# A change to a kernel

A Trainium2 kernel in raw Bass. Each change is traced through the code before it is run; then its result is given, and at the end why.

## The inputs

From the reference program:

~~~python
D_MODEL = 1024
BATCH = 1
SEQ = 1024
DEPTH = 2
CONV_WIDTH = D_MODEL // 2
CONV_HEADS = 8
CONV_K = 3
POOL_WIDTH = D_MODEL // 2
POOL_WINDOWS = (2, 4, 8, 16)
POOL_GROUPS = len(POOL_WINDOWS)
POOL_GROUP_DIM = POOL_WIDTH // POOL_GROUPS
MIX_WIDTH = CONV_WIDTH + POOL_WIDTH
IN_COLS = 4 * CONV_WIDTH + 2 * POOL_WIDTH
NORM_EPS = 1e-6
DEPTH_2 = 1
CHUNK = 64
Q_BLOCK = 128
GMLP_BLOCK = 128
A_GROUPS = 4
A_GDIM = 64
A_WIDTH = A_GROUPS * A_GDIM
B_HEADS = 4
B_QK_DIM = 64
B_V_DIM = 2 * B_QK_DIM
B_WIDTH = B_HEADS * B_V_DIM
C_HEADS = 4
C_HEAD_DIM = 64
C_WIDTH = C_HEADS * C_HEAD_DIM
IDX_HEADS = 8
IDX_DIM = 32
TOPK_MAX = 256
MIX_WIDTH_2 = A_WIDTH + B_WIDTH + C_WIDTH
FFN_HIDDEN = -(-8 * D_MODEL // (3 * 256)) * 256
OFF_A_U = 0
OFF_A_V = OFF_A_U + A_WIDTH
OFF_B_Q = OFF_A_V + A_WIDTH
OFF_B_K = OFF_B_Q + B_HEADS * 2 * B_QK_DIM
OFF_B_V = OFF_B_K + B_HEADS * 2 * B_QK_DIM
OFF_C_Q = OFF_B_V + B_WIDTH
OFF_C_K = OFF_C_Q + C_WIDTH
OFF_C_V = OFF_C_K + C_WIDTH
def setup_inputs(seed=0):
    out = dict(first_inputs(seed))
    for name, value in second_inputs(seed + 1).items():
        if name != "x":
            out[name + "_2"] = value
    return out
def setup_inputs(seed=0):
    import zlib
    import numpy as np
    out = dict(_drawn_inputs(seed))
    spreads = {}
    factors = {'gmlp_b_s_2': 3.404,
     'gmlp_ln_g_2': 7.49,
     'gmlp_ln_b_2': 37.571,
     'lam_q1_2': 4.993,
     'lam_k1_2': 3.666,
     'lam_k2_2': 3.278,
     'diff_subln_g_2': 5.303,
     'ln1_b_2': 2.675,
     'ln2_b_2': 2.84}
    for name, (base, spread) in spreads.items():
        noise = np.random.default_rng([zlib.crc32(name.encode()), seed]).standard_normal(out[name].shape)
        drawn = base * np.exp(spread * noise) if base else spread * noise
        out[name] = jnp.asarray(drawn.astype(out[name].dtype))
    for name, factor in factors.items():
        out[name] = (out[name] * factor).astype(out[name].dtype)
    return out
~~~

## The kernel

This version passes the check below. Parts that the changes do not touch are left out, as marked.

~~~python
import math
from contextlib import ExitStack, contextmanager
import concourse.bass as bass
from concourse import mybir
FP32 = mybir.dt.float32
FP32R = mybir.dt.float32r
INT32 = mybir.dt.int32
BF16 = mybir.dt.bfloat16
ALU = mybir.AluOpType
ACT = mybir.ActivationFunctionType
AX = mybir.AxisListType
P = 128
D = 1024
T = 1024
KT = D // P
TT = T // P
HALF = 512
# ... lines 18 to 33 left out
BH, BQK, BV = 4, 64, 128
CH, CD = 4, 64
IH, ID = 8, 32
TOPK = 256
# ... lines 38 to 65 left out
SEL0 = TOPK // P
N_TS = TT - SEL0
N_SEL = sum(i + 1 for i in range(SEL0, TT))
# ... lines 69 to 74 left out
EARLY_SEL = (SEL0, SEL0 + 1)
# ... lines 76 to 78 left out
def sel_at(i):
    return P * sum(j + 1 for j in range(SEL0, i))
N_PROJ = 14
S_AU, S_BQ, S_BK, S_CQ, S_CK = 0, 2, 6, 10, 12
S_VW, S_IQ, S_IK, S_LN, S_SPARE, S_SPARE2 = 2, 10, 12, 10, 12, 13
N_UNITS = 14
ITEMS = BH + CH // 2
# ... lines 86 to 95 left out
    at = sum(BITS_IN_V) + sum(k for n_, k in BITS_IN_UNIT.items() if n_ < n)
# ... lines 97 to 102 left out
N_ITEMS = TT * ITEMS
PPS = [(item, a, w) for item in range(N_ITEMS) for a, w in pieces(P * (item // ITEMS + 1))]
def pairs_of(item):
    return [q for q in range(len(PPS)) if PPS[q][0] == item]
# ... lines 107 to 115 left out
class Tally:
    def __init__(self, eng, sem, start=0):
        self.eng, self.sem, self.n, self.off = eng, sem, start, 0
    def did(self, instruction):
        instruction.then_inc(self.sem, 1)
        self.n += 1
        self.eng.wait_ge(self.sem, self.n + self.off)
    def did_behind(self, instruction):
        instruction.then_inc(self.sem, 1)
        self.n += 1
        self.eng.wait_ge(self.sem, self.n - 1 + self.off)
    def catch_up(self):
        self.eng.wait_ge(self.sem, self.n + self.off)
# ... lines 129 to 137 left out
        tally.n, tally.off = start + per * count, 0
def build(nc, x, c, w_ada, b_ada, g_pre, w_in, w_conv, w_pool, pool_scale, w_out, g_post,
# ... lines 140 to 151 left out
    with ExitStack() as ctx:
        def sb(name, shape, dt=FP32):
            return ctx.enter_context(nc.sbuf_tensor(name, shape, dt))
        def sem(name):
            return ctx.enter_context(nc.semaphore(name))
        with ExitStack() as inner:
            act_hi = inner.enter_context(nc.sbuf_tensor("act_hi", [P, KT, T], FP32R))
# ... lines 159 to 163 left out
        prob = [[act_region[:, r + m, :] for m in range(2)] for r in (2, 4, KT + 2)]
# ... lines 165 to 183 left out
        with over() as t:
            w_raw = [t(f"w_raw{s}", [P, KT, P]) for s in range(2)]
            w_hi = [t(f"w_hi{s}", [P, KT, P], FP32R) for s in range(2)]
            w_lo = [t(f"w_lo{s}", [P, KT, P], FP32R) for s in range(2)]
# ... lines 188 to 216 left out
        with over() as t:
# ... lines 218 to 221 left out
            proj = t("proj", [P, N_PROJ, T])
        with over() as t:
            t("under_score", [P, TT, T])
            sel_bias = t("sel_bias", [P, N_SEL * P], FP32R)
# ... lines 226 to 273 left out
        one_id = sb("one_id", [P, P], FP32R)
# ... lines 275 to 287 left out
        neg_max = sb("neg_max", [P, 3, 2, 2])
        q_scale = sb("q_scale", [P, 2])
        o_ss = sb("o_ss", [P, TT, BH])
        den = sb("den", [P, N_ITEMS, 2])
# ... lines 292 to 303 left out
        bank = [ctx.enter_context(nc.psum_tensor(f"pair{i}", [P, T], FP32)) for i in range(4)]
# ... lines 305 to 363 left out
        (x_kept, iq_copied, ik_copied, iwT_done, iw_ready, score_mm, relu_done, score_added, p3_copied,
         vw_hi_done, vw_lo_done, vc_done, vc_copied, pool_lo, gm_loaded, wsT_done, wsT_copied, v_normed,
         ln_var, ln_rstd, gm_done, mix_ready, dist_ready, logits_done, ttr_done, exp_done, attn_ready,
         pT_done, pT_copied, pv_done, ob_taken, c_taken, ob_sum, ob_sq, ob_var, ob_rstd, sel_done) = (sem(n) for n in (
# ... lines 368 to 391 left out
        bits_done, cand_ready, signs_done = sem("bits_done"), sem("cand_ready"), sem("signs_done")
# ... lines 393 to 400 left out
        def keys(i):
            return P * (i + 1)
# ... lines 403 to 470 left out
        LATE_SLOT = [0, 1, 2, 3, 4, 5, 0, 1, 2, 3, 4, 5, 2, 3, 4, 2, 0, 1, 2, 3, 4, 5, 0, 1]
# ... lines 472 to 534 left out
        def _(sp):
# ... lines 536 to 560 left out
            def load_late(l, m):
                s_, t = divmod(KT + m, KT)
                layer, third = divmod(ADA_EARLY + s_, 3)
                if LATE_SLOT[m] in LATE_SLOT[:m]:
                    last = max(i for i in range(m) if LATE_SLOT[i] == LATE_SLOT[m])
                    sp.wait_ge(late_used, KT + last + 1)
# ... lines 567 to 644 left out
            sp.wait_ge(pv_done, group(N_ITEMS, 0))
# ... lines 646 to 846 left out
        def _(act):
# ... lines 848 to 868 left out
            for t in range(TT):
                act.wait_ge(x_tile[t], 16)
                A(x_junk[t], yT[:, t, :], ACT.Square, accum_out=rstd_col[:, t:t + 1]).then_inc(x_squared, 1)
# ... lines 872 to 875 left out
            def hi_at(u):
                act.wait_ge(unit_done, 1 + u)
                act.wait_ge(raw_loaded[u % 2], 16 * (u // 2 + 1))
                A(w_hi[u % 2][:], w_raw[u % 2][:], ACT.Copy).then_inc(hi_ready, 1)
            def hi_next(base, j, per, r):
# ... lines 881 to 883 left out
                A(w_hi[s_][:], w_raw[s_][:], ACT.Copy).then_inc(hi_ready, 1)
# ... lines 885 to 887 left out
            def in_hi(l, a, ks):
                for k in ks:
                    act.wait_ge(t_ready, (2 * l + a) * KT + k + 1)
                    A(act_hi[:, k, half(a)], yT[:, k, half(a)], ACT.Identity, bias=mod[:, l, k:k + 1]).then_inc(s_hi, 1)
            def y_hi(l, a, ks):
                for k in ks:
                    A(act_hi[:, k, half(a)], yT[:, k, half(a)], ACT.Copy).then_inc(s_hi, 1)
# ... lines 895 to 900 left out
            def x_hi(a, ks):
                for k in ks:
                    x_updated(1, a, k)
                    A(act_hi[:, k, half(a)], xT[:, k, half(a)], ACT.Copy).then_inc(s_hi, 1)
# ... lines 905 to 1008 left out
            def out1_hi(l, n):
                act.wait_ge(*b_done.at(MS * last_of(l) + (4, 6)[n]))
                act.wait_ge(raw_loaded[n], 16 * (u_out(l) // 2 + 1))
                A(w_hi[n][:], w_raw[n][:], ACT.Copy).then_inc(hi_ready, 1)
            def y1_hi(l, n):
# ... lines 1014 to 1019 left out
                A(act_hi[:, k, half(0)], yT[:, k, half(0)], ACT.Copy).then_inc(s_hi, 1)
# ... lines 1021 to 1066 left out
            for r, row in enumerate((scale_row, shift_row)):
# ... lines 1068 to 1070 left out
                A(w_hi[r][:], w_raw[r][:], ACT.Copy).then_inc(hi_ready, 1)
                if r == 0:
                    act.wait_ge(par_ready, 2)
                    A(lam[:], lam[:], ACT.Exp).then_inc(lam_exp, 1)
            act.wait_ge(mod_ready, 1)
            in_hi(0, 0, range(KT))
            for l in range(LAYERS):
# ... lines 1078 to 1102 left out
                for q, r in enumerate(HALF_ORDER[1]):
# ... lines 1104 to 1151 left out
            for g in range(4):
                A(proj[32 * g:32 * g + 32, S_IK, :], bank[2][0:32, :], ACT.Copy).then_inc(ik_copied, 1)
            hi_next(U_IDX, 0, 2, 1)
            A(proj[:, S_IQ, :], bank[0][:], ACT.Copy).then_inc(iq_copied, 1)
            act.wait_ge(unit_done, 1 + U_IDX + 2 + 2)
            A(proj[:, S_IQ + 1, :], bank[1][:], ACT.Copy).then_inc(iq_copied, 1)
            act.wait_ge(raw_loaded[U_PROJ % 2 ^ 1], 16 * ((U_PROJ + 1) // 2 + 1))
            A(w_hi[(U_PROJ + 1) % 2][:], w_raw[(U_PROJ + 1) % 2][:], ACT.Copy).then_inc(hi_ready, 1)
# ... lines 1160 to 1175 left out
            def unit_hi(n):
                u = U_PROJ + n
                act.wait_ge(unit_done, 1 + u)
                act.wait_ge(raw_loaded[u % 2], 16 * (u // 2 + 1))
                A(w_hi[u % 2][:], w_raw[u % 2][:], ACT.Copy).then_inc(hi_ready, 1)
            two_signs = proj[:, S_SPARE, :].bitcast(BF16)
            sign_out = {3: junk[:].bitcast(BF16)[:, 0:keys(3)], 5: two_signs[:, 0:keys(5)],
                        6: two_signs[:, keys(5):keys(5) + keys(6)]}
            def bit_signs(s_):
                act.wait_ge(cand_ready, s_ + 1)
                for i in SIGN_TILES:
                    q = column(i)
                    A(sign_out[i], score[:, sel_at(i):sel_at(i) + keys(i)], ACT.Sign,
                      bias=f32(cand[:, q:q + 1]), accum_out=cnt[:, q:q + 1]).then_inc(signs_done, 1)
            for r in range(2):
                v_hi(1, r)
                unit_hi(2 + r)
                A(proj[:, S_AU + r, :], bank[(3, 0)[r]][:], ACT.Gelu_apprx_tanh).then_inc(p3_copied, 1)
# ... lines 1194 to 1198 left out
                A(av_nat[:, t, :], o[:, 0:A_W], ACT.Gelu_apprx_tanh).then_inc(vc_copied, 1)
                A(cv_nat[:, t, :], o[:, A_W:HALF], ACT.Copy).then_inc(vc_copied, 1)
                for s_ in bits_in_v(t):
                    bit_signs(s_)
            act.wait_ge(wsT_done, 1)
            A(wsT, bank[2][:, 0:AG * P].rearrange("p (g t) -> p g t", g=AG), ACT.Copy).then_inc(wsT_copied, 1)
            act.wait_ge(dist_iota, 1)
# ... lines 1206 to 1215 stand in the diff
                    A(ln_stat[:, 1], ln_stat[:, 1], ACT.Sqrt).then_inc(ln_rstd, 1)
                if n == N_UNITS - 3:
                    act.wait_ge(mix_ready, MIX_CHUNKS)
                if n == N_UNITS - 1:
# ... lines 1220 to 1226 stand in the diff
                    A(proj[:, UNIT_SLOT[n], :], o, ACT.Copy, scale=q_scale[:, n - 10:n - 9]).then_inc(p3_copied, 1)
                else:
# ... lines 1229 to 1243 stand in the diff
                act.wait_ge(pT_done, g + 1)
# ... lines 1245 to 1256 stand in the diff
                        act.wait_ge(ob_sum, i)
                    A(junk[:], bank[3][:, 0:HALF], ACT.Square).then_inc(ob_sq, 1)
                    A(o_nat(i), bank[3][:, 0:HALF].rearrange("p (a c) -> p a c", a=2), ACT.Copy).then_inc(ob_taken, 1)
                if groups_of(k) == 2:
                    turned(k, 1)
                if i and it == 2:
                    act.wait_ge(cT_done, i)
                    A(act_hi[:, 6:8, (i - 1) * P:i * P], cT_bank, ACT.Copy).then_inc(c_hi, 1)
                if i == TT - 1 and it < MIX_CHUNKS:
                    b, a = divmod(it, 2)
                    act.wait_ge(sel_done, N_TS)
                    A(act_hi[:, b, a * HALF:(a + 1) * HALF], proj[:, S_AU + b, a * HALF:(a + 1) * HALF], ACT.Copy)\
                        .then_inc(s_hi, 1)
                if k == 7 * ITEMS + 2:
# ... lines 1271 to 1276 left out
            A(act_hi[:, 6:8, T - P:T], cT_bank, ACT.Copy).then_inc(c_hi, 1)
            def o_turned(a):
                for h in range(BH):
                    act.wait_ge(obT_done, a * BH + h + 1)
                    A(act_hi[:, 2 + h, half(a)], bank[2 + h % 2][:, half(h // 2)], ACT.Identity, scale=sub_gain[:])\
# ... lines 1282 to 1295 left out
            def x1_hi(a, ks):
                for k in ks:
                    act.wait_ge(ln_t, a * KT + k + 1)
                    A(act_hi[:, k, half(a)], z[:, k, half(a)], ACT.Identity, bias=params2[:, KT + k:KT + k + 1])\
# ... lines 1300 to 1383 left out
            for i, n in enumerate((T4, T1, T2)):
# ... lines 1385 to 1426 left out
            for a in range(N_DOWN):
                g, d = divmod(a, KT)
# ... lines 1429 to 1445 left out
            def out_take(t):
                act.wait_ge(outT_done, TT // 2 + t + 1)
                A(staged(t), bank[2 + t % 2][:], ACT.Copy, accum_out=out_stat(t, SUM_1)).then_inc(out_copied, 1)
            def out_square(t):
                act.wait_ge(out_mean, MEANS.index(t) + 1)
                A(squared(t), staged(t), ACT.Square, bias=out_stat(t, NEG_MEAN), accum_out=out_stat(t, RSTD))\
# ... lines 1452 to 1473 left out
        def _(dve):
# ... lines 1475 to 1578 left out
            def in_lo(l, a, ks):
                for k in ks:
                    dve.wait_ge(s_hi, (4 * l + a) * KT + k + 1)
                    v.scalar_tensor_tensor(act_lo[:, k, half(a)], yT[:, k, half(a)], mod[:, l, k:k + 1],
                                           f32(act_hi[:, k, half(a)]), ALU.add, ALU.subtract).then_inc(s_lo, 1)
# ... lines 1584 to 1746 left out
            def y1_lo(l, n):
# ... lines 1748 to 1750 left out
                v.tensor_tensor(act_lo[:, k, half(0)], yT[:, k, half(0)], f32(act_hi[:, k, half(0)]), ALU.subtract)                    .then_inc(s_lo, 1)
# ... lines 1752 to 1758 left out
            def block_turns(l):
# ... lines 1760 to 1782 left out
                for p in range(first, final + 1):
                    last = p == final
# ... lines 1785 to 1942 left out
            for n, (i, a, w, hh) in enumerate(ROUNDS):
                sc = score[:, sel_at(i) + a:sel_at(i) + a + w]
# ... lines 1945 to 1955 left out
                if hh and a + w == keys(i):
                    own.did(v.memset(score[0:CHUNK, sel_at(i) + keys(i) - CHUNK:sel_at(i) + keys(i)], -3.0e38))
            def tile(i):
                return score[:, sel_at(i):sel_at(i) + keys(i)]
            for q, i in enumerate(range(SEL0, TT)):
                own.did(v.tensor_scalar(buf_b[:, 0:keys(i)], tile(i), 0.0, 0.0, ALU.is_ge, ALU.add,
                                        accum_out=cnt[:, column(i):column(i) + 1]))
            own.did(v.tensor_scalar(sign[:], cnt[:], float(TOPK), None, ALU.is_ge))
            for i in range(SEL0, TT):
                q, n = column(i), keys(i)
# ... lines 1966 to 1969 left out
            for i in range(SEL0, TT):
# ... lines 1971 to 1977 left out
            def bit_step(s_, spare=(buf_b, proj[:, S_SPARE2, :])):
                v.tensor_scalar(cand[:], thr[:], bit_val[:, s_:s_ + 1], None, ALU.bitwise_or).then_inc(cand_ready, 1)
                dve.wait_ge(cand_ready, s_ + 1)
                for n, i in enumerate(COUNT_TILES):
                    q = column(i)
                    own.did_behind(v.tensor_scalar(spare[n % 2][:, 0:keys(i)], tile(i), f32(cand[:, q:q + 1]), 0.0,
                                                   ALU.is_ge, ALU.add, accum_out=cnt[:, q:q + 1]))
# ... lines 1985 to 1989 left out
            def sign_settle():
                own.did(v.tensor_scalar(f32(cand[:, sign_cols]), f32(thr[:, sign_cols]), -1.0, None, ALU.mult))
                for i in SIGN_TILES:
                    q, c_ = column(i), cnt[:, column(i):column(i) + 1]
                    own.did(v.tensor_scalar(buf_b[:, 0:keys(i)], tile(i), f32(cand[:, q:q + 1]), 0.0,
                                            ALU.is_gt, ALU.add, accum_out=c_))
                    own.did(v.tensor_scalar(c_, c_, 2.0, -float(keys(i)), ALU.mult, ALU.add))
# ... lines 1997 to 2006 left out
            tmp = proj[:, S_SPARE, :].rearrange("p (t g c) -> p t g c", g=AG, c=AD)
# ... lines 2008 to 2027 left out
            def mixer_out(c_):
                b, a = divmod(c_, 2)
# ... lines 2030 to 2033 left out
                u_ = proj[:, S_AU + b, a * HALF:(a + 1) * HALF]
# ... lines 2035 to 2046 left out
            def select(i, step):
                q, n = column(i), keys(i)
                t1, eq = thr_s[:, q:q + 1], buf_b[:, 0:n]
                same = junk[:, 0:n] if i in EARLY_SEL else act_region[:, 0, 0:n]
                if step == 0:
                    own.did(v.tensor_scalar(tile(i), tile(i), sign[:, q:q + 1], None, ALU.mult))
                if step == 1:
                    own.did(v.tensor_scalar(eq, tile(i), t1, 0.0, ALU.is_gt, ALU.add, accum_out=cnt[:, q:q + 1]))
                    own.did(v.tensor_scalar(cnt[:, q:q + 1], cnt[:, q:q + 1], -1.0, float(TOPK), ALU.mult, ALU.add))
                if step == 2:
                    own.did(v.tensor_scalar(same, tile(i), t1, None, ALU.is_equal))
                if step == 3:
                    own.did(v.tensor_tensor_scan(eq, ones[:, 0:1].broadcast_to([P, n]), same, 0.0, ALU.mult, ALU.add))
                if step == 4:
                    own.did(v.scalar_tensor_tensor(eq, eq, cnt[:, q:q + 1], same, ALU.is_le, ALU.mult))
                if step == 5:
                    v.scalar_tensor_tensor(sel_bias[:, sel_at(i):sel_at(i) + n], tile(i), t1, eq, ALU.is_le, ALU.subtract)\
                        .then_inc(sel_done, 1)
                    dve.wait_ge(sel_done, i - SEL0 + 1)
            def biased(item):
                i, it = divmod(item, ITEMS)
                if item >= 3:
                    dve.wait_ge(pT_done, group(item - 2, 0))
                for p_, q in enumerate(pairs_of(item)):
                    a, w = PPS[q][1:]
                    dve.wait_ge(logits_done, q + 1)
                    if p_:
                        dve.wait_ge(ttr_done, 2 * q)
                    for m in range(2):
                        head = it if it < BH else 2 * (it - BH) + m
                        off = (q % 2) * HALF
                        v.tensor_tensor_reduce(
                            out=prob[item % 3][m][:, a:a + w], in0=bank[m][:, off:off + w],
                            in1=dist_bias[:, (TT - 1 - i) * P + a:(TT - 1 - i) * P + a + w], op0=ALU.add, op1=ALU.min,
                            scale=-slope(head), scalar=neg_max[:, item % 3, m, 0:1] if p_ else 3.0e38,
                            accum_out=neg_max[:, item % 3, m, p_:p_ + 1]).then_inc(ttr_done, 1)
            def combine(item):
                n = keys(item // ITEMS)
                p0, p1 = (prob[item % 3][m][:, 0:n] for m in range(2))
                dve.wait_ge(exp_done, 2 * item + 2)
                own.did(v.reciprocal(den_r[:, 0:1], den[:, item, 1:2]))
                own.did(v.scalar_tensor_tensor(den_r[:, 1:2], den[:, item, 0:1], den_r[:, 0:1], lam[:, 0:1],
                                               ALU.mult, ALU.mult))
                v.scalar_tensor_tensor(p0, p1, den_r[:, 1:2], p0, ALU.mult, ALU.add).then_inc(attn_ready, 1)
            def c_out(i):
                k = i * ITEMS + BH
                dve.wait_ge(pv_done, group(k + 1, 1) + 1)
                own.did(v.reciprocal(c_den[:], den[:, k:k + 2, :].rearrange("p a m -> p (a m)")))
# ... lines 2095 to 2099 left out
            def c_low(i):
                dve.wait_ge(c_hi, i + 1)
                v.tensor_tensor(act_lo[:, 6:8, i * P:(i + 1) * P], cT_bank, f32(act_hi[:, 6:8, i * P:(i + 1) * P]),
# ... lines 2103 to 2107 left out
            def ob_variance(a):
                dve.wait_ge(ob_sum, 4 * a + 4)
                ss, od = o_ss[:, tiles(a)], o_den[:, tiles(a), :]
                den0 = den[:].rearrange("p (i t) m -> p i t m", t=ITEMS)[:, tiles(a), 0:BH, 0]
# ... lines 2112 to 2116 left out
            def ob_scale(a):
                dve.wait_ge(ob_rstd, a + 1)
                ss = o_ss[:, tiles(a)]
                own.did(v.tensor_tensor(ss, ss, o_den[:, tiles(a), :], ALU.mult))
                dve.wait_ge(ob_taken, 4 * a + 4)
                o_ = av_nat if a == 0 else proj[:, S_BQ:S_BQ + TT // 2, 0:HALF]
                o4 = o_.rearrange("p b (n e) -> p b n e", e=BV)
                if a == 0:
                    r4 = ss.rearrange("p i (b n) -> p (i b) n", n=2).unsqueeze(3).broadcast_to([P, TT, 2, BV])
                else:
# ... lines 2127 to 2143 stand in the diff
                if i == TT - 1 and it >= 2:
                    b, a = divmod(it - 2, 2)
                    dve.wait_ge(s_hi, SP_MIX + it - 1)
                    v.tensor_tensor(act_lo[:, b, a * HALF:(a + 1) * HALF],
                                    proj[:, S_AU + b, a * HALF:(a + 1) * HALF],
                                    f32(act_hi[:, b, a * HALF:(a + 1) * HALF]), ALU.subtract).then_inc(s_lo, 1)
                if i and it == 0:
                    c_out(i - 1)
                if i and it == 3:
                    c_low(i - 1)
                if it == 5:
                    ob_squares(i)
                if k == 7 * ITEMS + 1:
                    ob_variance(0)
                if k == 7 * ITEMS + 4:
                    ob_scale(0)
            dve.wait_ge(pool_lo, N_UNITS + 2)
            dve.sem_inc(lo_ready, N_UNITS + 2)
# ... lines 2162 to 2165 left out
            def o_turned_low(a):
                for h in range(BH):
                    dve.wait_ge(s_hi, SP_OB + a * BH + h + 1)
                    v.scalar_tensor_tensor(act_lo[:, 2 + h, half(a)], bank[2 + h % 2][:, half(h // 2)], sub_gain[:],
                                           f32(act_hi[:, 2 + h, half(a)]), ALU.mult, ALU.subtract).then_inc(s_lo, 1)
# ... lines 2171 to 2195 left out
            def x1_lo(a, ks):
                for k in ks:
                    dve.wait_ge(s_hi, SP_X1 + a * KT + k + 1)
                    v.scalar_tensor_tensor(act_lo[:, k, half(a)], z[:, k, half(a)], params2[:, KT + k:KT + k + 1],
                                           f32(act_hi[:, k, half(a)]), ALU.add, ALU.subtract).then_inc(s_lo, 1)
# ... lines 2201 to 2244 left out
            def t_sums():
                for a in range(2):
                    k = slice(2 * a, 2 * a + 2)
# ... lines 2248 to 2326 left out
            def accumulate(d, b, a=None):
                zz = z[:, d, :] if a is None else z[:, d, half(a)]
                o = bank[b][:] if a is None else bank[b][:, half(a)]
# ... lines 2330 to 2336 left out
            for i, n in enumerate((T4, T1)):
# ... lines 2338 to 2409 left out
            def tile_add(i, h):
# ... lines 2411 to 2413 left out
                v.tensor_tensor_reduce(out=staged(t)[:, half(h)], in0=bank[i % 2][:, half(h)], in1=staged(t)[:, half(h)],
                                       op0=ALU.add, op1=ALU.add, scale=1.0, scalar=0.0,
                                       accum_out=out_stat(t, SUM_1 + h)).then_inc(tile_added, 1)
# ... lines 2417 to 2471 left out
        def _(pe):
            mm = nc.tensor.matmul
# ... lines 2474 to 2522 left out
            def spread(a, n):
                pe.wait_ge(diag_ready, n)
                mm(bank[2][:, half(a)], ones[:], rstd_diag[:, half(a)], start=True, stop=True).then_inc(rstd_spread, 1)
# ... lines 2526 to 2556 left out
            def product(u, slot, pair, split=None, kt=KT, hi=act_hi, lo=act_lo, sems=(s_hi, s_lo)):
# ... lines 2558 to 2570 left out
            def half_product(u, b, a, wait_split=None, order=range(KT), hi=act_hi, lo=act_lo, between=None, tokens=None):
# ... lines 2572 to 2575 left out
                for k in order:
# ... lines 2577 to 2580 left out
                    for w, x_ in ((w_hi, hi), (w_lo, hi), (w_hi, lo)):
                        if wait_split and x_ is lo:
# ... lines 2583 to 2586 left out
            def half_pair(u, banks, a, wait_split, kt=KT, hi=act_hi, lo=act_lo, tokens=None, second=None):
# ... lines 2588 to 2639 left out
            def x_stat(a, k0):
                for k in (k0, k0 + 1):
                    pe.wait_ge(xsq_ready, a * KT + k + 1)
                    for t in range(TT // 2):
                        i = mm(bank[3][:, a * HALF + t:a * HALF + t + 1], x_square(k)[:, t * P:(t + 1) * P], ones[:, 0:1],
# ... lines 2645 to 2647 left out
            def in_product(p, i):
# ... lines 2649 to 2683 left out
                for k in range(KB):
                    if M_T[i] is None:
# ... lines 2686 to 2690 left out
                    for w, x_ in ((hi, x_hi), (lo, x_hi), (hi, x_lo)):
                        i_ = mm(o, w[:, k, :], x_, start=(k == 0 and w is hi and x_ is x_hi and i not in M_MORE),
                                stop=(k == KB - 1 and x_ is x_lo), skip_group_check=i in M_MORE)
                i_.then_inc(b_done.sem, 1)
            def block_mixing(p):
# ... lines 2696 to 2698 left out
                for h in range(2):
                    i_ = mm(mix_bank(p)[:, half(h)], wpool_now, win_a[:, PAD + h * HALF:PAD + (h + 1) * HALF],
# ... lines 2701 to 2714 left out
            def out1_pair(l):
                def row(n, c_):
# ... lines 2717 to 2719 left out
                    for w, x_ in ((w_hi, act_hi), (w_lo, act_hi), (w_hi, act_lo)):
                        if n == 0 and x_ is act_lo:
                            split_at((4 * l + 2) * KT, c_, True)
                        i_ = mm(bank[n][:, half(0)], w[n][:, k, :], x_[:, k, half(0)],
                                start=(c_ == 0 and w is w_hi and x_ is act_hi), stop=(c_ == KT - 1 and x_ is act_lo))
# ... lines 2725 to 2739 left out
            for l in range(LAYERS):
                base, out0 = l * UL, l * UL + P1_UNITS
                for q, r in enumerate(HALF_ORDER[0]):
# ... lines 2743 to 2751 left out
                    half_product(base + q, r % SPLIT, r // SPLIT, (lambda k, low: split_at(4 * l * KT, k, low)) if q == 0 else None,
                                 between=chain_step, tokens=0)
# ... lines 2754 to 2761 left out
                for q, r in enumerate(HALF_ORDER[1]):
# ... lines 2763 to 2795 left out
                for d in range(KT):
# ... lines 2797 to 2803 left out
                    half_product(out0 + KT + d, d % 2, 1, (lambda k, low: split_at((4 * l + 3) * KT, k, low)) if d == 0 else None,
                                 between=chain_spread)
# ... lines 2806 to 2814 left out
            def v_chunk(n, between=(), middle=None):
                g, t = divmod(n, TT)
# ... lines 2817 to 2821 left out
                for k in range(KT):
# ... lines 2823 to 2827 left out
                    if middle and k == KT // 2:
                        middle()
                    for c_, (x_, w) in enumerate(((act_hi, vw_hi), (act_hi, vw_lo), (act_lo, vw_hi))):
                        if n == 0 and c_ == 2:
                            split_at(SP_X, k, True)
                        i_ = mm(o, x_[:, k, t * P:(t + 1) * P], w[:, k, :], start=(k == 0 and c_ == 0),
# ... lines 2834 to 2836 left out
                    for k_, n_ in between:
                        if k_ == k:
                            index_round(n_)
            def index_round(n):
# ... lines 2841 to 2844 left out
                    for t in range(TT):
                        i_ = tr(bank[3][:, t * 64:(t + 1) * 64], index_tmp[:, t * P:(t + 1) * P], identity[0:64, 0:64])
                    i_.then_inc(iwT_done, 1)
                for g in range(4):
                    if n:
                        pe.wait_ge(relu_done, 4 * (n - 1) + g + 1)
                    at = slice(32 * g, 32 * g + 32)
# ... lines 2852 to 2872 stand in the diff
            v_chunk(2)
            v_chunk(3)
            pe.wait_ge(o_copied, 4 * KT)
            pe.wait_ge(y_scaled, 2 * LAYERS * (KT // 2))
            product(U_IDX, 0, 2, split=SP_X + KT)
            pe.wait_ge(vc_copied, 4)
            product(U_IDX + 1, 1, 0)
# ... lines 2880 to 2884 left out
            unit(0, 3, rounds_in(4) + [(s_ + KT, n) for s_, n in rounds_in(5)])
            pe.wait_ge(vc_copied, TT)
            unit(1, 0)
# ... lines 2888 to 2892 left out
                i_ = tr(bank[2][:, g * P:(g + 1) * P], ws_raw[:, g, :], identity[:])
            i_.then_inc(wsT_done, 1)
            for n in range(2, N_UNITS):
                if n == 2:
                    pe.wait_ge(p3_copied, 2)
                elif n == 3:
# ... lines 2899 to 2905 stand in the diff
                        b, a = divmod(c_, 2)
                        for gg in range(2):
                            for t in range(HALF // P):
                                tt = a * (HALF // P) + t
                                i_ = mm(bank[2 + a][AD * gg:AD * (gg + 1), b * HALF + t * P:b * HALF + (t + 1) * P],
# ... lines 2911 to 2935 stand in the diff
                    pe.wait_ge(attn_ready, i * BH + item % ITEMS + 1)
                else:
                    pe.wait_ge(exp_done, 2 * item + k + 1)
                if g:
                    pe.wait_ge(pT_copied, g)
                for t in range(i + 1):
                    i_ = tr(bank[2][:, t * P:(t + 1) * P], prob[item % 3][k][:, t * P:(t + 1) * P], identity[:])
                i_.then_inc(pT_done, 1)
            def values(item, k):
                g = group(item, k)
                i, it = divmod(item, ITEMS)
                pe.wait_ge(pT_copied, g + 1)
                if i:
                    pe.wait_ge(ob_taken if it < BH else c_taken, i)
                if i and it >= BH:
                    pe.wait_ge(c_lo, i)
                for t in range(i + 1):
                    if it < BH:
                        o, w = bank[3][:, it * P:(it + 1) * P], bv_nat[:, t, it * P:(it + 1) * P]
                    else:
                        c_ = (2 * (it - BH) + k) * CD
                        o, w = bank[3][:, HALF + c_:HALF + c_ + CD], cv_nat[:, t, c_:c_ + CD]
                    i_ = mm(o, probT[g % 2][:, t * P:(t + 1) * P], w, start=(t == 0), stop=(t == i))
                i_.then_inc(pv_done, 1)
            def c_turn(i):
                pe.wait_ge(c_taken, i + 1)
                if i:
                    pe.wait_ge(c_lo, i)
# ... lines 2964 to 2972 stand in the diff
                    logits(ahead[0])
                if k:
                    values(k - 1, groups_of(k - 1) - 1)
                if groups_of(k) == 2:
                    turn(k, 0)
                if len(ahead) > 1:
                    logits(ahead[1])
# ... lines 2980 to 2982 left out
                if i and it == 1:
                    c_turn(i - 1)
            values(N_ITEMS - 1, 1)
            c_turn(TT - 1)
            def o_turn(a):
                pe.wait_ge(ob_normed, a + 1)
                for h in range(BH):
# ... lines 2990 to 2997 left out
            def o_split(a, k, low):
                if 2 <= k < 2 + BH:
                    if low:
                        pe.wait_ge(s_lo, SP_OB + a * BH + k - 1)
                    else:
                        pe.wait_ge(s_hi, SP_OB + a * BH + k - 1)
# ... lines 3004 to 3008 left out
            def ln_mean(a):
                pe.wait_ge(z_added, (a + 1) * (KT - 1))
                mm(bank[2][:, half(a)], ones[:], sum2[:, half(a)], start=True, stop=False)
                pe.wait_ge(z_ready, (a + 1) * KT)
                mm(bank[2][:, half(a)], ones[:], z[:, KT - 1, half(a)], start=False, stop=True).then_inc(mean_mm, 1)
            def ln_variance(a):
# ... lines 3015 to 3018 left out
                for n, src in enumerate(sums):
                    for t in range(TT // 2):
                        i_ = mm(bank[3][:, a * HALF + t:a * HALF + t + 1], src[:, t * P:(t + 1) * P], ones[:, 0:1],
                                start=n + t == 0, stop=n == len(sums) - 1 and t == TT // 2 - 1)
                i_.then_inc(var_mm, 1)
            def ln_spread(a):
                pe.wait_ge(diag2_ready, a + 1)
                mm(bank[2][:, half(a)], ones[:], rstd2_diag[:, half(a)], start=True, stop=True).then_inc(rstd2_spread, 1)
# ... lines 3027 to 3045 left out
            for q in range(SPLIT):
# ... lines 3047 to 3050 left out
                half_product(U_FFN + q, q, 0, (lambda k, low: x1_split(0, k, low)) if q == 0 else None,
                             between=(lambda: ln_spread(1)) if q == 3 else None)
# ... lines 3053 to 3059 left out
            def gu_product(p, i):
# ... lines 3061 to 3081 left out
                for k in range(KB):
                    if p == 0 and M_T[i] is not None:
                        pe.wait_ge(*t_lo.at(2 * M_T[i] + k // 2 + 1))
                    for w, x_ in ((hi, x_hi), (lo, x_hi), (hi, x_lo)):
                        i_ = mm(o, w[:, k, :], x_[:, k, :], start=(k == 0 and w is hi and x_ is x_hi and i not in M_MORE),
                                stop=(k == KB - 1 and x_ is x_lo), skip_group_check=i in M_MORE)
                i_.then_inc(m_done.sem, 1)
            def down_product(a):
                g, d = divmod(a, KT)
# ... lines 3091 to 3098 left out
                for k in range(n):
# ... lines 3100 to 3104 left out
                    for w, x_ in ((hi, x_hi), (lo, x_hi), (hi, x_lo)):
                        for h in range(2):
                            i_ = mm(bank[a % 2][:, half(h)], w[:, k, :], x_[:, h, :],
                                    start=(k == 0 and w is hi and x_ is x_hi), stop=(k == n - 1 and x_ is x_lo))
# ... lines 3109 to 3135 left out
            def tile_half(i, h):
# ... lines 3137 to 3141 left out
                for f in range(FG):
                    pe.wait_ge(f_hi_done, FB + f + 1)
                    pe.wait_ge(f_lo_done, FB + f + 1)
                    for x_, w in ((f_hi, wl_hi), (f_lo, wl_hi), (f_hi, wl_lo)):
                        i_ = mm(bank[i % 2][:, half(h)], x_[:, f, t * P:(t + 1) * P], w[:, f, half(h)],
                                start=(f == 0 and x_ is f_hi and w is wl_hi), stop=(f == FG - 1 and w is wl_lo))
# ... lines 3148 to 3180 left out
~~~

## The check

Each version is built for the chip and then run in the instruction-level simulator with its race detector on. The run must end, and the outputs must be finite and agree with the reference within bounds. A version can fail by a data race, a semaphore race, a deadlock, NaN or inf, wrong values, a read of memory that it has not written, or a refusal by the build. The simulator fills memory that was never written with NaN and refuses most reads of bytes that still belong to an earlier tile.

## Change 1, to the kernel above

~~~diff
--- before.py
+++ after.py
@@ -1206,10 +1206,19 @@
             A(dist_bias[:], dist_bias[:], ACT.Abs).then_inc(dist_signed, 1)
             act.wait_ge(dist_signed, 1)
             A(dist_bias[:], dist_bias[:], ACT.Copy, scale=-1.0).then_inc(dist_signed, 1)
+            def exps(item):
+                n = keys(item // ITEMS)
+                last = pairs_of(item)[-1]
+                for m in range(2):
+                    act.wait_ge(ttr_done, 2 * last + m + 1)
+                    A(prob[item % 3][m][:, 0:n], prob[item % 3][m][:, 0:n], ACT.Exp, scale=-1.0,
+                      bias=neg_max[:, item % 3, m, n > HALF:(n > HALF) + 1],
+                      accum_out=den[:, item, m:m + 1]).then_inc(exp_done, 1)
             for n in range(2, N_UNITS):
                 if n < N_UNITS - 1:
                     unit_hi(n + 2)
                 else:
+                    exps(0)
                     act.wait_ge(unit_done, 1 + U_PROJ + n + 2)
                 if n == MIX_AFTER - 2:
                     act.wait_ge(ln_var, 1)
@@ -1220,7 +1229,7 @@
                     act.wait_ge(bits_done, 1)
                 if n == 12:
                     act.wait_ge(signs_done, len(SIGN_TILES) * BITS)
-                o = bank[n % 2][:]
+                o = bank[n % 2 if n < N_UNITS - 1 else 3][:]
                 if n < 6:
                     A(proj[:, UNIT_SLOT[n], :], o, ACT.Copy, scale=BQK ** -0.5 / slope(n - 2)).then_inc(p3_copied, 1)
                 elif 10 <= n < 12:
@@ -1229,15 +1238,6 @@
                     A(proj[:, UNIT_SLOT[n], :], o, ACT.Copy).then_inc(p3_copied, 1)
                 for s_ in bits_in_unit(n):
                     bit_signs(s_)
-            unit_hi(N_UNITS + 1)
-            def exps(item):
-                n = keys(item // ITEMS)
-                last = pairs_of(item)[-1]
-                for m in range(2):
-                    act.wait_ge(ttr_done, 2 * last + m + 1)
-                    A(prob[item % 3][m][:, 0:n], prob[item % 3][m][:, 0:n], ACT.Exp, scale=-1.0,
-                      bias=neg_max[:, item % 3, m, n > HALF:(n > HALF) + 1],
-                      accum_out=den[:, item, m:m + 1]).then_inc(exp_done, 1)
             def turned(item, k):
                 g = group(item, k)
                 n = keys(item // ITEMS)
@@ -1245,12 +1245,13 @@
                 if g >= 2:
                     act.wait_ge(pv_done, g - 1)
                 A(probT[g % 2][:, 0:n], bank[2][:, 0:n], ACT.Copy).then_inc(pT_copied, 1)
-            exps(0)
             for k in range(N_ITEMS):
                 i, it = divmod(k, ITEMS)
                 if k + 1 < N_ITEMS:
                     exps(k + 1)
                 turned(k, 0)
+                if k == 2:
+                    unit_hi(N_UNITS + 1)
                 if it == BH:
                     act.wait_ge(pv_done, group(k - 1, 0) + 1)
                     if i:
@@ -2127,17 +2128,21 @@
                     r4 = ss.unsqueeze(3).broadcast_to([P, TT // 2, BH, BV])
                 v.tensor_tensor(o4, o4, r4, ALU.mult).then_inc(ob_normed, 1)
             dve.sem_inc(bits_done, 1)
-            for i in EARLY_SEL:
-                for step in range(6):
-                    select(i, step)
+            for step in range(6):
+                select(EARLY_SEL[0], step)
             dve.wait_ge(dist_ready, 1)
             biased(0)
+            biased(1)
+            for step in range(3):
+                select(EARLY_SEL[1], step)
             for k in range(N_ITEMS):
                 i, it = divmod(k, ITEMS)
-                if k + 1 < N_ITEMS:
+                if 1 < k + 1 < N_ITEMS:
                     biased(k + 1)
                 if it < BH:
                     combine(k)
+                if k < 3:
+                    select(EARLY_SEL[1], k + 3)
                 for s_, at in SELECT_FROM.items():
                     if at <= k < at + 6:
                         select(s_, k - at)
@@ -2852,21 +2857,45 @@
                     mm(bank[1 + g // 2][:, (g % 2) * HALF:(g % 2) * HALF + w],
                        proj[at, S_IQ + hh, i * P:(i + 1) * P], proj[at, S_IK, a:a + w],
                        start=True, stop=True).then_inc(score_mm, 1)
-            def unit(n, pair, between=()):
+            def unit(n, pair, between=(), order=range(KT), middle=None):
                 u = U_PROJ + n
                 pe.wait_ge(hi_ready, 1 + u + 2)
                 pe.wait_ge(pool_lo, n + 1)
-                for k in range(KT):
+                for step, k in enumerate(order):
+                    if middle and step == KT // 2:
+                        middle()
                     for w, a in ((w_hi, act_hi), (w_hi, act_lo), (w_lo, act_hi)):
                         for h in range(2):
                             i_ = mm(bank[pair][:, h * HALF:(h + 1) * HALF], w[u % 2][:, k, :],
-                                    a[:, k, h * HALF:(h + 1) * HALF], start=(k == 0 and w is w_hi and a is act_hi),
-                                    stop=(k == KT - 1 and w is w_lo))
-                    if k == KT - 1:
+                                    a[:, k, h * HALF:(h + 1) * HALF], start=(step == 0 and w is w_hi and a is act_hi),
+                                    stop=(step == KT - 1 and w is w_lo))
+                    if step == KT - 1:
                         i_.then_inc(unit_done, 1)
                     for s_, n_ in between:
-                        if s_ // 2 == k:
+                        if s_ // 2 == step:
                             index_round(n_)
+            def logits(q):
+                item, a, w = PPS[q]
+                i, it = divmod(item, ITEMS)
+                if q >= 2:
+                    pe.wait_ge(ttr_done, 2 * (q - 1))
+                q_, k_ = (S_BQ + it, S_BK + it) if it < BH else (S_CQ + it - BH, S_CK + it - BH)
+                picked = it >= BH and i >= SEL0
+                off = (q % 2) * HALF
+                if picked:
+                    pe.wait_ge(sel_done, i - SEL0 + 1)
+                    for m in range(2):
+                        mm(bank[m][:, off:off + w], one_id[:], sel_bias[:, sel_at(i) + a:sel_at(i) + a + w],
+                           start=True, stop=False)
+                for m in range(2):
+                    at = slice(64 * m, 64 * m + 64)
+                    i_ = mm(bank[m][:, off:off + w], proj[at, q_, i * P:(i + 1) * P], proj[at, k_, a:a + w],
+                            start=not picked, stop=True)
+                i_.then_inc(logits_done, 1)
+            def first_logits():
+                pe.wait_ge(p3_copied, N_UNITS - 1)
+                logits(0)
+                logits(1)
             v_chunk(0)
             y_stat(1, 1, 6)
             v_chunk(1, middle=lambda: spread(1, 8))
@@ -2899,7 +2928,10 @@
                     pe.wait_ge(vc_copied, 3 * TT)
                 else:
                     pe.wait_ge(p3_copied, n - 1)
-                unit(n, n % 2)
+                if n < N_UNITS - 1:
+                    unit(n, n % 2)
+                else:
+                    unit(n, 3, order=(2, 3, 4, 5, 0, 1, 6, 7), middle=first_logits)
                 if n == MIX_AFTER:
                     pe.wait_ge(v_normed, 1)
                     for c_ in range(MIX_CHUNKS):
@@ -2911,25 +2943,6 @@
                                         av_nat[:, tt, (2 * b + gg) * AD:(2 * b + gg + 1) * AD], wsT[:, 2 * b + gg, :],
                                         start=True, stop=True)
                         i_.then_inc(gm_done, 1)
-            pe.wait_ge(p3_copied, N_UNITS)
-            def logits(q):
-                item, a, w = PPS[q]
-                i, it = divmod(item, ITEMS)
-                if q >= 2:
-                    pe.wait_ge(ttr_done, 2 * (q - 1))
-                q_, k_ = (S_BQ + it, S_BK + it) if it < BH else (S_CQ + it - BH, S_CK + it - BH)
-                picked = it >= BH and i >= SEL0
-                off = (q % 2) * HALF
-                if picked:
-                    pe.wait_ge(sel_done, i - SEL0 + 1)
-                    for m in range(2):
-                        mm(bank[m][:, off:off + w], one_id[:], sel_bias[:, sel_at(i) + a:sel_at(i) + a + w],
-                           start=True, stop=False)
-                for m in range(2):
-                    at = slice(64 * m, 64 * m + 64)
-                    i_ = mm(bank[m][:, off:off + w], proj[at, q_, i * P:(i + 1) * P], proj[at, k_, a:a + w],
-                            start=not picked, stop=True)
-                i_.then_inc(logits_done, 1)
             def turn(item, k):
                 g, i = group(item, k), item // ITEMS
                 if item % ITEMS < BH:
@@ -2964,9 +2977,9 @@
                 for b in range(2):
                     i_ = tr(cT_bank[:, b, :], c_nat[:, b * P:(b + 1) * P], identity[:])
                 i_.then_inc(cT_done, 1)
-            logits(0)
-            logits(1)
             for k in range(N_ITEMS):
+                if k == 1:
+                    pe.wait_ge(p3_copied, N_UNITS)
                 i, it = divmod(k, ITEMS)
                 ahead = pairs_of(k + 2) if k + 2 < N_ITEMS else []
                 if ahead:
~~~

### Trace

1. Hunks in the diff's order.
   - ACT: `exps` is defined earlier. `exps(0)` moves into trip n=13, before the wait on `unit_done`. Unit 13 is copied from `bank[3]`. `unit_hi(N_UNITS + 1)` moves to item k=2.
   - DVE: `select(2, 0..5)`, then `biased(0)`, `biased(1)`, `select(3, 0..2)`. Steps 3..5 of tile 3 go to k=0,1,2, and the loop skips `biased(1)`.
   - PE: `unit` gains `order` and `middle`. `logits` is defined earlier. `first_logits` waits for `p3_copied` 13 and issues logits 0 and 1. Unit 13 uses bank 3. The wait for `p3_copied` 14 moves to k=1.

2. Sizes: ITEMS=6, N_ITEMS=48, PPS[0]=(0,0,128), PPS[1]=(1,0,128), PPS[2]=(2,0,128). Each `bank[i]` is [P,1024] fp32, two PSUM banks, so `off` 0 and 512 are different PSUM banks.

3. Accumulation in `unit`. With order (2,3,4,5,0,1,6,7), start is `step == 0 and w is w_hi and a is act_hi`, so k=2 starts both halves. The last pair is `(w_lo, act_hi)` at step 7, so stop and `unit_done` fall on k=7's final matmul. Default calls have step equal to k, and `between` keeps its timing. The logits in the middle write bank pairs 0 and 1, so their start flags clear nothing in pair 3. The unit's sum survives the interruption.

4. Do `biased` and `exps` overwrite activations that unit 13 still reads? `prob` is `act_region[:, r + m, :]` for r in (2, 4, KT+2): rows 2,3; rows 4,5; rows 10,11. Going by the KT offset, rows 10,11 look like act_lo 2,3, though the act_lo lines are left out. `middle()` runs at step 4, after k=2,3,4,5 for both act_hi and act_lo. Matmuls complete in program order per the Trainium skill's TensorE page, so `logits_done` 1 implies those reads ended. `biased(0)` waits for `logits_done` 1 and `biased(1)` for 2. Rows 0,1,6,7, still needed, are in no `prob`. `biased(2)` waits for `logits_done` 3, issued after the whole unit. The chosen order protects exactly the overwritten rows.

5. Are banks 0 and 1 free for the early logits? Unit 12 used bank 0 and unit 11 bank 1. `pe.wait_ge(p3_copied, N_UNITS - 1)` is 13, covering units 0..12. Those copies also supply BQ and BK (the slot list UNIT_SLOT is left out; scaling by n<6 and 10..11 agrees with BQ, BK, CQ, CK in that order). Logits 0 and 1 read only BQ/BK slots 2,3 and 6,7. Unit 13's result, in that order CK's second slot 13, is first read by item 5, issued at k=3, after the k=1 wait for 14.

6. Is bank 3 free when unit 13 starts? The gm matmuls write `bank[2 + a]`. PE waits for `p3_copied` 12 before unit 13. ACT's copy for n=11 comes after `act.wait_ge(mix_ready, MIX_CHUNKS)`, so mixing is finished by then. On the other side, `values(0, ...)` at k=1 is the next bank 3 writer, and `if k == 1: pe.wait_ge(p3_copied, N_UNITS)` precedes it. At k=0 PE does `logits(2)` and `turn(0, 0)`: `logits(2)` waits for `ttr_done` 2, covering q=0's two reads of offset 0; `turn` writes bank 2, already released by mixing, after `attn_ready` 1. There is no conflict with ACT's read of bank 3.

7. Does ACT's earlier `exps(0)` close a cycle? ACT n=13 needs `ttr_done` 1, 2. DVE needs `logits_done` 1, which PE gives mid-unit 13. PE needs hi for unit 13 (`unit_hi(13)` at n=11), `pool_lo` 14 and `p3_copied` 13, given by ACT at n=12. None needs ACT n=13. DVE's `bits_done` precedes its selection, so ACT's later `bits_done` wait is met. Then ACT waits for `unit_done`, PE finishing without DVE or ACT. k=0: `exps(1)` needs `ttr_done` 3 and 4, given by `biased(1)`, which precedes `combine(0)`; `combine(0)` needs `exp_done` 2, already done. PE `logits(2)` needs 2. `turned(0,0)` follows `turn(0,0)`. PE at k=1 waits for p3 14, issued by ACT before its item loop. It closes without a cycle.

8. `biased` skip: `1 < k + 1` drops only k=0, so each item is biased once, in order. `biased(2)` at k=1 uses prob 2; `biased(3)` at k=2 waits for `pT_done` of group(1, 0), whose turn occurs at PE k=1 after `combine(1)` at DVE k=1. The rotation of three is preserved.

9. `unit_hi(15)` at k=2: it waits for `unit_done` of unit 13 and, if `U_PROJ` is even, writes w_hi[1], with nothing left reading it. Unit 14's split is still made at n=12. Could Pool, waiting for `hi_ready` of unit 15, hold something needed at k=0..2? `dist_ready` is the candidate; its incrementing line is left out. Its inputs, `dist_signed`, come before the unit loop. ACT at k=0..2 needs only `ttr_done`, `pT_done` and, at `turned` g>=2, `pv_done`; PE and DVE supply these. No printed line shows Pool between them.

10. Tile 3 selection split. Step 2 writes `junk[:, 0:512]`, steps 3 and 4 read it at k=0 and 1. ACT next writes junk at it==BH, item 4, after `pv_done` of item 3, which needs `combine(3)` at DVE k=3. Ordered. `buf_b` carries eq through k=2; `biased` and `combine` do not touch it, and `ob_squares` starts at k=5. Step 5 gives `sel_done` 2 after tile 2's 1. Tile 3 is wanted first by item 22, far later.

11. Could another tile from `SELECT_FROM` start at k<=1 and overwrite `buf_b` between tile 3's steps? A start of 0 would put step 1 of tile 4 at k=1, ahead of tile 3's step 5 at k=2. The dictionary is left out, so this cannot be decided. Tile 4 is needed only near k=26, which gives no pressure for such a start. Their `act_region` row 0 writes come at start+2, after `biased(2)` and hence after unit 13.

12. Other moved reads: `neg_max` slots 0 and 1 are distinct; `den[:, 0]` is written once. `probT` is written after ACT's `unit_done` wait. Operands are the same kinds as before, on the same engines.

13. Weighing: the riskiest new access is DVE's and ACT's overwriting of rows 2..5 while unit 13 runs, closed by the order `(2, 3, 4, 5, 0, 1, 6, 7)` with `middle` at step 4 and the wait on `logits_done`. Residual doubt is in the unseen `SELECT_FROM` values and Pool's order. No printed line yields a fault, so a pass is expected.

Verdict before the run: it passes the check (chance of passing: 81 in 100).

### Result

The version passed the check.

## Why change 1 passed

A near version failed with a data race:

~~~text
PsumBankConflict: PSUM bank conflict (core 0): Activation READ(pair1) and the earlier PE WRITE(pair1) both use PSUM bank 2, partitions 0-31, and nothing orders them: the earlier instruction is PE instruction #4474 and engine Activation is only synchronized with PE instructions through #4472.
Prior Instruction I-14655 :  PE Matmult out=[dt.float32@pair1_set:[[1024, 128], [1, 128]]] in=[dt.float32@proj_set+925696:[[14336, 64], [1, 128]], dt.float32@proj_set+921600:[[14336, 64], [1, 128]]] start_tensor_calc=True stop_tensor_calc=True tile_size=(64, 128) tile_position=(64, 0)  update:S[logits_done]++1
[cut]
~~~

From that version to this one:

~~~diff
--- before.py
+++ after.py
@@ -1230,5 +1230,5 @@
                 if n == 12:
                     act.wait_ge(signs_done, len(SIGN_TILES) * BITS)
-                o = bank[n % 2][:]
+                o = bank[n % 2 if n < N_UNITS - 1 else 3][:]
                 if n < 6:
                     A(proj[:, UNIT_SLOT[n], :], o, ACT.Copy, scale=BQK ** -0.5 / slope(n - 2)).then_inc(p3_copied, 1)
~~~

The easiest place to break is ACT's late copy of unit 13. PE now runs `logits(0)` and `logits(1)` inside that unit, writing bank pairs 0 and 1, and at k=0 goes on to `logits(2)` before `if k == 1: pe.wait_ge(p3_copied, N_UNITS)`. Unit 13 therefore accumulates in pair 3 through `unit(n, 3, ...)`, and ACT copies it from `bank[n % 2 if n < N_UNITS - 1 else 3][:]`. The next printed writer of pair 3, `values(0, 0)`, comes after the k=1 wait.

The near version kept `bank[n % 2][:]`, so ACT read pair 1. The message's PE operands are proj slots 4 and 8 on partitions 64 to 127. That is item 2 with m=1, so `logits(2)` writing `bank[1]` from column 0. ACT had waited only for unit 13's `unit_done`, and that matmul follows it. The rule comes from the message, and the Trainium skill's PSUM page agrees: two engines on one bank and quadrant need an order.

The activations overwritten early are safe for another reason. `order=(2, 3, 4, 5, 0, 1, 6, 7)` finishes rows 2 to 5 before `middle`, and `biased` waits for `logits_done`, raised by later matmuls of the same engine.

The trace in hindsight. The forecast was right. Step 6 decided the bank question and step 4 the overwritten rows. Step 8 is false in "`pT_done` of group(1, 0), whose turn occurs at PE k=1": the wait is for count 1, since `turned` waits for `g + 1` for its own group, and item 0's turn at PE k=0 gives it. Step 9 is false in "ACT at k=0..2 needs only `ttr_done`, `pT_done`" and `pv_done`: `unit_hi(N_UNITS + 1)` at k=2 also waits for `raw_loaded`. Its "w_hi[1]" assumes a parity of `U_PROJ` that is not printed. Steps 4, 5, 9 and 11 lean on left-out lines: act_lo's rows, UNIT_SLOT, the `dist_ready` source and `SELECT_FROM`. The pass shows no hang and no harmful `buf_b` overlap in the simulator; chip behaviour is not run.

To carry over. When work is hoisted into an accumulation and the wait for its evacuation moves later, check that the matmul output and the evacuating read name the same bank, and that no later matmul issued before that wait writes it.
